# A change to a kernel

A Trainium2 kernel in raw Bass. Each change is traced through the code before it is run; then its result is given, and at the end why.

## The inputs

From the reference program:

~~~python
D_MODEL = 2048
BATCH = 1
SEQ = 256
DEPTH = 1
N_META = 16
BLOCK = 128
PAD = BLOCK - N_META
ATT_WIDTH = D_MODEL // 2
ATT_HEAD_DIM = 64
ATT_Q_HEADS = ATT_WIDTH // ATT_HEAD_DIM
ATT_KV_HEADS = 2
ATT_GROUP = ATT_Q_HEADS // ATT_KV_HEADS
ATT_KV_WIDTH = ATT_KV_HEADS * ATT_HEAD_DIM
WINDOW = 128
ROPE_THETA = 10000.0
RET_WIDTH = D_MODEL - ATT_WIDTH
RET_HEAD_DIM = 256
RET_HEADS = RET_WIDTH // RET_HEAD_DIM
MIX_WIDTH = ATT_WIDTH + RET_WIDTH
SPLITS = [ATT_WIDTH,
          ATT_WIDTH + ATT_KV_WIDTH,
          ATT_WIDTH + 2 * ATT_KV_WIDTH,
          ATT_WIDTH + 2 * ATT_KV_WIDTH + RET_WIDTH,
          ATT_WIDTH + 2 * ATT_KV_WIDTH + 2 * RET_WIDTH,
          ATT_WIDTH + 2 * ATT_KV_WIDTH + 3 * RET_WIDTH]
IN_COLS = ATT_WIDTH + 2 * ATT_KV_WIDTH + 4 * RET_WIDTH
PEER_HEADS = 8
PEER_N_KEYS = 128
PEER_N_EXPERTS = PEER_N_KEYS * PEER_N_KEYS
PEER_D_KEY = 256
PEER_HALF = PEER_D_KEY // 2
PEER_TOPK = 16
PEER_TOKEN_BLOCK = 128
LN_EPS = 1e-5
def setup_inputs(seed: int = 0) -> dict:
    key = jax.random.key(seed)
    ks = jax.random.split(key, 16)
    nrm = lambda k, shape: jax.random.normal(k, shape, jnp.float32)
    x = nrm(ks[0], (BATCH, SEQ, D_MODEL))
    meta_tokens = nrm(ks[1], (N_META, D_MODEL))
    ln_in_g = 1.0 + 0.02 * nrm(ks[2], (D_MODEL,))
    ln_in_b = 0.02 * nrm(ks[3], (D_MODEL,))
    beta = DEEPNORM_BETA
    col_scale = jnp.concatenate([
        jnp.ones((ATT_WIDTH + ATT_KV_WIDTH,), jnp.float32),
        jnp.full((ATT_KV_WIDTH,), beta, jnp.float32),
        jnp.ones((2 * RET_WIDTH,), jnp.float32),
        jnp.full((RET_WIDTH,), beta, jnp.float32),
        jnp.ones((RET_WIDTH,), jnp.float32)])
    w_in = nrm(ks[4], (DEPTH, D_MODEL, IN_COLS)) * (D_MODEL ** -0.5) * col_scale
    att_sinks = 0.5 * nrm(ks[5], (DEPTH, ATT_Q_HEADS))
    w_out = nrm(ks[6], (DEPTH, MIX_WIDTH, D_MODEL)) * (MIX_WIDTH ** -0.5) * beta
    ln_mix_g = 1.0 + 0.02 * nrm(ks[7], (DEPTH, D_MODEL))
    ln_mix_b = 0.02 * nrm(ks[8], (DEPTH, D_MODEL))
    peer_wq = nrm(ks[9], (DEPTH, D_MODEL, PEER_HEADS * PEER_D_KEY)) * (D_MODEL ** -0.5)
    peer_subkeys = nrm(ks[10], (DEPTH, PEER_HEADS, 2, PEER_N_KEYS, PEER_HALF)) * (PEER_HALF ** -0.5)
    peer_u = nrm(ks[11], (DEPTH, PEER_N_EXPERTS, D_MODEL)) * (D_MODEL ** -0.5)
    peer_v = nrm(ks[12], (DEPTH, PEER_N_EXPERTS, D_MODEL)) * beta
    ln_ffn_g = 1.0 + 0.02 * nrm(ks[13], (DEPTH, D_MODEL))
    ln_ffn_b = 0.02 * nrm(ks[14], (DEPTH, D_MODEL))
    return {"x": x, "meta_tokens": meta_tokens, "ln_in_g": ln_in_g, "ln_in_b": ln_in_b,
            "w_in": w_in, "att_sinks": att_sinks, "w_out": w_out,
            "ln_mix_g": ln_mix_g, "ln_mix_b": ln_mix_b,
            "peer_wq": peer_wq, "peer_subkeys": peer_subkeys, "peer_u": peer_u, "peer_v": peer_v,
            "ln_ffn_g": ln_ffn_g, "ln_ffn_b": ln_ffn_b}
def setup_inputs(seed=0):
    import zlib
    import numpy as np
    out = dict(_drawn_inputs(seed))
    spreads = {}
    factors = {'att_sinks': 8.0, 'ln_ffn_g': 2.779, 'ln_ffn_b': 2.788}
    for name, (base, spread) in spreads.items():
        noise = np.random.default_rng([zlib.crc32(name.encode()), seed]).standard_normal(out[name].shape)
        drawn = base * np.exp(spread * noise) if base else spread * noise
        out[name] = __import__('jax').numpy.asarray(drawn.astype(out[name].dtype))
    for name, factor in factors.items():
        out[name] = (out[name] * factor).astype(out[name].dtype)
    return out
~~~

## The kernel

This version passes the check below. Parts that the changes do not touch are left out, as marked.

~~~python
import math
from contextlib import ExitStack
import concourse.bass as bass
from concourse import mybir
F32 = mybir.dt.float32
F32R = mybir.dt.float32r
U32 = mybir.dt.uint32
ALU = mybir.AluOpType
ACT = mybir.ActivationFunctionType
AX = mybir.AxisListType
P = 128
D = 2048
KC = D // P
META = 16
TILES = 2
TOK = TILES * P
KEYS = META + TOK
GCOLS = 512
QK = 4
QUARTERS = KC // QK
NRAW, NSPLIT = 2, 3
AQ_HEADS, AHD = 16, 64
RET_HEADS, RHD = 4, 256
COL_AK = AQ_HEADS * AHD
COL_RET = COL_AK + 4 * AHD
# ... lines 26 to 37 stand in the diff
C_DECAY = C_MASK + 144 + 256
C_END = C_DECAY + RET_HEADS * 2 * TOK
def projection_groups():
    groups = [("aq", 0, 512, (0, 1)), ("aq", 512, 512, (0, 1)), ("akv", COL_AK, 256, (0, 1, 2))]
    width = RET_HEADS * RHD
    for pair in range(2):
        for n, kind in enumerate(("rq", "rk", "rv", "rg")):
# ... lines 45 to 47 left out
GROUPS = projection_groups()
def schedule():
    rope = lambda g: [("rope", g, b) for b in GROUPS[g][3]]
    copy = lambda g: [("copy", g, b) for b in GROUPS[g][3]]
# ... lines 52 to 67 left out
class Plan:
    def __init__(self):
# ... lines 70 to 80 left out
        def tile(key, engines):
            self.unit[key] = len(self.readers)
            self.readers.append(tuple(engines))
        for job in SCHED:
# ... lines 85 to 99 left out
                    tile(("ps", job[1], b), ("act",))
# ... lines 101 to 115 left out
        self.freed = []
        for who in self.readers:
# ... lines 118 to 121 left out
            self.freed.append(now)
PLAN = Plan()
def build(nc, x, meta, ln_in_g, ln_in_b, w_in, sinks, w_out, ln_mix_g, ln_mix_b, wq, subkeys,
          peer_u, peer_v, ln_ffn_g, ln_ffn_b, consts, ident_c, iota_c, out):
    with ExitStack() as ctx:
        sem = lambda name: ctx.enter_context(nc.semaphore(name))
        def at(name, shape, offset, dt=F32):
# ... lines 129 to 135 stand in the diff
        ids = small("ids", [TILES, PICKS], U32)
        gates = small("gates", [TILES, PICKS])
        sc2 = small("sc2", [P])
# ... lines 139 to 145 stand in the diff
        r_hT = r_stream + 4 * (4 * TOK + 4 * KEYS + 5 * GCOLS)
        r_work = r_hT + 4 * KC * KEYS
        r_qT = r_work + 8 * KB
        r_rest = r_qT + 8 * KB
        r_hT_lo = r_rest
# ... lines 151 to 176 left out
        work = at("work", [8 * TOK], r_work)
        prob = work[:, :].rearrange("p (h k) -> p h k", h=8)
        qT = at("qT", [8, TOK], r_qT)
        stage = at("stage", [2, GCOLS], r_misc)
        pT = at("pT", [2, 4, P], r_misc + 4 * KB)
        kT = at("kT", [2, KEYS], r_misc + 8 * KB)
# ... lines 183 to 193 stand in the diff
        pj = [psum(f"pj{i}") for i in range(4)]
        tb = [psum(f"tb{i}") for i in range(2)]
        db = [psum(f"db{i}") for i in range(2)]
        consts_in = sem("consts_in")
        x_in = [sem(f"x_in{i}") for i in range(3)]
        gb_in = sem("gb_in")
        raw_in = [sem(f"raw_in{i}") for i in range(NRAW)]
        hi_done = sem("hi_done")
        lo_done = {"pool": sem("lo_done_pool"), "dve": sem("lo_done_dve")}
        w_used = sem("w_used")
        saved, back = sem("saved"), sem("back")
        tables_in = sem("tables_in")
        pj_full = sem("pj_full")
        pj_read = {"dve": sem("pj_read_dve"), "act": sem("pj_read_act")}
        t_full, t_hi = sem("t_full"), sem("t_hi")
        t_read = {"dve": sem("t_read_dve"), "act": sem("t_read_act")}
        d_full, d_read = sem("d_full"), sem("d_read")
        stage_full = sem("stage_full")
        dve_step = sem("dve_step")
        act_step = sem("act_step")
        norm_var, norm_sd = sem("norm_var"), sem("norm_sd")
        ln_part, ln_done = sem("ln_part"), sem("ln_done")
# ... lines 216 to 222 stand in the diff
            half = AHD // 2 if kind[0] == "a" else RHD // 2
            o = (C_ROPE_A if kind[0] == "a" else C_ROPE_R) + b * 2 * half
            return consts_sb[0:n, o:o + half], consts_sb[0:n, o + half:o + 2 * half]
        mask = [consts_sb[:, C_MASK:C_MASK + 144], consts_sb[:, C_MASK + 144:C_MASK + 400]]
# ... lines 227 to 238 left out
        def wait_used(eng, n):
# ... lines 240 to 242 left out
            else:
                eng.wait_ge(w_used, group * (QUARTERS - 1) + q + 1)
        def lo_by(n):
            return "dve" if n >= first_out + 7 and n % 2 else "pool"
        def wait_split(eng, n):
            eng.wait_ge(lo_done[lo_by(n)], sum(lo_by(m) == lo_by(n) for m in range(n + 1)))
        def split_rest(eng, n):
            cols = loads[n][2]
            eng.tensor_tensor(w_lo[:, n % NSPLIT, :, 0:cols], w_raw[:, n % NRAW, :, 0:cols],
                              w_hi[:, n % NSPLIT, :, 0:cols].bitcast(F32), ALU.subtract).then_inc(lo_done[lo_by(n)], 1)
        def wait_t_read(eng, t):
# ... lines 254 to 266 stand in the diff
        sv, si, sif = by_key(0), by_key(1).bitcast(U32), by_key(2)
# ... lines 268 to 277 stand in the diff
            sp.dma_start(h[:, 0, :], x[0:P, :]).then_inc(x_in[0], 16)
            sp.dma_start(h[:, 1, :], x[P:TOK, :]).then_inc(x_in[1], 16)
            sp.dma_start(gb[:, 0, :], ln_in_g.partition_broadcast(P)).then_inc(gb_in, 16)
# ... lines 281 to 287 stand in the diff
                    wait_split(sp, n - NRAW)
                sp.dma_start(w_raw[:, n % NRAW, :, 0:cols],
                             src[q * QK * P:(q + 1) * QK * P, c0:c0 + cols]
                             .rearrange("(k p) c -> p k c", p=P)).then_inc(raw_in[n % NRAW], 16)
                if n == NRAW + NSPLIT - 1:
                    sp.wait_ge(ln_part, 4 * TILES)
                    sp.wait_ge(ln_done, 1)
                    sp.dma_start(consts_sb[:, :], consts).then_inc(tables_in, 16)
                    for tile in range(TILES):
                        sp.dma_start(h_saved[tile * P:(tile + 1) * P, :], h[:, tile, :]).then_inc(saved, 16)
                if n == first_out + NSPLIT + 2:
                    sp.wait_ge(d_full, PLAN.d[("retO", 3)][0] + 1)
                    sp.wait_ge(ret_gated, 4)
                    sp.wait_ge(saved, 32)
                    for tile in range(TILES):
                        sp.dma_start(h[:, tile, :], h_saved[tile * P:(tile + 1) * P, :]).then_inc(back, 16)
                    sp.dma_start(gb[:, 0, :], ln_mix_g.partition_broadcast(P)).then_inc(gb_in, 16)
                    sp.dma_start(gb[:, 1, :], ln_mix_b.partition_broadcast(P)).then_inc(gb_in, 16)
                if n >= first_wq and n % QUARTERS == QUARTERS - 1:
                    sub = (n - first_wq) // QUARTERS
                    if sub:
                        sp.wait_ge(t_full, PLAN.t[("subT", sub - 1)][0] + 1)
# ... lines 310 to 323 stand in the diff
            def unit_bank(u):
                if u >= 4:
                    for e, n in PLAN.freed[u - 4].items():
                        pe.wait_ge(pj_read[e], n)
                return pj[u % 4]
# ... lines 329 to 356 left out
            for job in SCHED:
# ... lines 358 to 384 left out
                elif kind == "rope":
# ... lines 386 to 389 left out
                    src = stage[:, PLAN.stage[job] % 2, :]
# ... lines 391 to 411 left out
                elif kind == "attO":
# ... lines 413 to 426 left out
                    for pair, t in enumerate(PLAN.t[job]):
                        bank = t_bank(t)
                        for e in range(2):
                            src = prob[:, 2 * pair + e, :]
# ... lines 431 to 516 left out
                elif kind == "ps":
                    tile = job[1]
                    if tile == 0:
                        pe.wait_ge(pj_read["act"], PLAN.freed[PLAN.unit[("pq", 3, 3)]]["act"])
                        wait_t_read(pe, PLAN.t[("subT", 3)][0])
                    for b in range(4):
                        bank = unit_bank(PLAN.unit[("ps", tile, b)])
# ... lines 524 to 526 left out
                                                    skT[:, m, :], start=True, stop=True)
                        last.then_inc(pj_full, 1)
            pe.wait_ge(alpha_ready, 1)
# ... lines 530 to 550 stand in the diff
            def link(ins):
                steps[0] += 1
                ins.then_inc(act_step, 1)
                act.wait_ge(act_step, steps[0])
            def norm_sqrt(n):
# ... lines 556 to 565 stand in the diff
                    act.wait_ge(raw_in[n % NRAW], 16 * (n // NRAW + 1))
                    if n >= NSPLIT:
                        wait_used(act, n - NSPLIT)
                    cols = loads[n][2]
                    nc.scalar.copy(w_hi[:, n % NSPLIT, :, 0:cols], w_raw[:, n % NRAW, :, 0:cols]).then_inc(hi_done, 1)
                    rounded[0] = n + 1
            for job in SCHED:
# ... lines 573 to 597 left out
                elif kind == "rope":
# ... lines 599 to 608 left out
                    src = tb[t % 2][:, 0:nch * n].rearrange("p (c n) -> p c n", c=nch)
# ... lines 610 to 639 left out
                elif kind == "attO":
                    _, g, tile = job
                    n0 = META if tile == 0 else P
                    for pair, t in enumerate(PLAN.t[job]):
                        act.wait_ge(t_full, t + 1)
                        src = tb[t % 2][:, :].rearrange("p (e k n) -> p e k n", e=2, k=2)
# ... lines 646 to 666 left out
                elif kind == "pq":
                    for b in range(4):
                        u = PLAN.unit[("pq", job[1], b)]
                        act.wait_ge(pj_full, u + 1)
                        nc.scalar.copy(pqT[:, 4 * job[1] + b, :], pj[u % 4][:, 0:TOK]).then_inc(pj_read["act"], 1)
# ... lines 672 to 703 stand in the diff
            nc.vector.tensor_scalar_add(rstd[0:n, 0, tiles], mv[0:n, tiles, 1], LN_EPS).then_inc(norm_var, 1)
            nc.vector.wait_ge(norm_sd, number + 1)
            link(nc.vector.reciprocal(rstd[0:n, 1, tiles], rstd[0:n, 0, tiles]))
        def norm_columns(parts, gain_bias, done):
            for dst, src, n, tile, cols in parts:
                last = nc.vector.scalar_tensor_tensor(out=dst, in0=src, scalar=mv[0:n, tile, 0:1],
                                                      in1=gain_bias[0:n, 0, cols], op0=ALU.subtract, op1=ALU.mult)
            link(last)
            for dst, src, n, tile, cols in parts:
                nc.vector.scalar_tensor_tensor(out=dst, in0=dst, scalar=rstd[0:n, 1, tile:tile + 1],
                                               in1=gain_bias[0:n, 1, cols], op0=ALU.mult, op1=ALU.add).then_inc(done, 1)
        @block.vector
        def _(dve):
            def picks(tile, part):
                if part == 0:
# ... lines 719 to 725 stand in the diff
                    link(nc.vector.match_replace(sc2[:, :], sv[:, m, 0:8], s3[:, m, :], -3e38))
                    link(nc.vector.max(sv[:, m, 8:16], sc2[:, :]))
# ... lines 728 to 768 stand in the diff
                a, b = r(ropeA), r(ropeB)
                s4 = src.rearrange("p (a s c) -> p a s c", a=heads, s=2)
                nc.vector.tensor_tensor(a, s4, bc(cos), ALU.mult)
                ins = nc.vector.tensor_tensor(b, s4, bc(sin), ALU.mult)
                ins.then_inc(pj_read["dve"], 1)
                return a, b
            def ln_rest(t, part, src):
                dve.wait_ge(t_hi, PLAN.t_split[t] + 1)
                nc.vector.tensor_tensor(hT_lo[part], src, hT[part].bitcast(F32), ALU.subtract).then_inc(t_read["dve"], 1)
# ... lines 778 to 784 left out
            for job in SCHED:
# ... lines 786 to 790 left out
                if kind == "ln" and job[1] == "meta":
                    t = PLAN.t[job][0]
                    part = (slice(None), slice(None), slice(TOK, KEYS))
                    ln_rest(t, part, tb[t % 2][:, 0:KC * META].rearrange("p (k n) -> p k n", k=KC))
                elif kind == "ln":
# ... lines 796 to 806 left out
                    def rests(q):
                        for tile in range(TILES):
                            t = PLAN.t[job][TILES * q + tile]
                            part = (slice(None), slice(4 * q, 4 * q + 4), slice(*spots[tile]))
                            ln_rest(t, part, tb[t % 2][:, :].rearrange("p (k n) -> p k n", k=4))
                    for q in range(4):
                        cols = slice(512 * q, 512 * q + 512)
# ... lines 814 to 825 left out
                elif kind == "retT":
                    t = PLAN.t[job][0]
                    part = (slice(None), slice(8 + 2 * job[1], 10 + 2 * job[1]), slice(None))
# ... lines 829 to 861 left out
                elif kind == "attS":
# ... lines 863 to 870 left out
                    for i, d in enumerate(PLAN.d[job]):
                        dve.wait_ge(d_full, d + 1)
                        h0 = 4 * (i // 2) + i % 2
# ... lines 874 to 890 left out
                elif kind == "attO":
# ... lines 892 to 894 left out
                    part = (slice(None), slice(4 * g, 4 * g + 4), slice(tile * P, (tile + 1) * P))
                    src = db[d % 2][:, :].rearrange("p (c n) -> p c n", c=4)
# ... lines 897 to 911 left out
                elif kind == "retO":
# ... lines 913 to 934 left out
                    nc.vector.tensor_tensor(gated[:, :, :], gated[:, :, :],
                                            rg[:, :, (hd % 2) * RHD:(hd % 2 + 1) * RHD], ALU.mult).then_inc(ret_gated, 1)
                elif kind == "out" and job[3] == QUARTERS:
# ... lines 938 to 940 left out
                    for b in range(TILES):
                        u = PLAN.unit[("out", g, b)]
                        dve.wait_ge(pj_full, u + 1)
                        hs = h[:, b, g * GCOLS:(g + 1) * GCOLS]
                        nc.vector.scalar_tensor_tensor(out=hs, in0=hs, scalar=ALPHA, in1=pj[u % 4][:, :],
# ... lines 946 to 985 stand in the diff
                if lo_by(n) == "pool":
# ... lines 987 to 1011 stand in the diff
    c = np.zeros((P, C_END), f)
    for b, first in ((0, META), (1, META + P), (2, 0)):
        pos = (first + np.arange(P)).astype(f)
        for dh, o in ((AHD, C_ROPE_A), (RHD, C_ROPE_R)):
            inv = f(10000.0) ** (-np.arange(0, dh, 2, dtype=f) / f(dh))
# ... lines 1017 to 1021 left out
    for o, lo, keys, tile in ((C_MASK, 0, META + P, 0), (C_MASK + META + P, META, TOK, 1)):
        diff = (META + tile * P + i) - (lo + np.arange(keys)[None, :])
        c[:, o:o + keys] = np.where((diff >= 0) & (diff < 128), 0.0, NEG)
    q = np.arange(TOK)[None, :]
    for hd in range(RET_HEADS):
        g = 1.0 - 2.0 ** (-5.0 - hd)
        own = np.where(q - i >= 0, g ** np.maximum(q - i, 0).astype(np.float64), 0.0)
        met = g ** (q + META - i).astype(np.float64)
# ... lines 1030 to 1036 stand in the diff
    import concourse.bacc as bacc
    from concourse.bass_utils import run_bass_kernel_spmd
    nc = bacc.Bacc("TRN2", target_bir_lowering=False, num_devices=1)
    consts, ident, iota = constants()
    given = {
        "x": np.asarray(x)[0], "meta": meta_tokens, "ln_in_g": ln_in_g, "ln_in_b": ln_in_b,
# ... lines 1043 to 1058 left out
~~~

## The check

Each version is built for the chip and then run in the instruction-level simulator with its race detector on. The run must end, and the outputs must be finite and agree with the reference within bounds. A version can fail by a data race, a semaphore race, a deadlock, NaN or inf, wrong values, a read of memory that it has not written, or a refusal by the build. The simulator fills memory that was never written with NaN and refuses most reads of bytes that still belong to an earlier tile. The race detector takes semaphore waits and drains, with what follows from them, as order. Queue order serves between TensorE's matmuls and transposes, except in the row-tile case below; on another engine it does not order a compute instruction's write after an earlier compute instruction's read, whatever the distance. It also counts as data races, when nothing orders them, two engines on one PSUM bank and 32-partition quadrant, reads included; two matmuls from different row tiles of one tiling mode into one bank and quadrant; and two Pool instructions in which different Q7 cores both read or both write the same 16 partitions, the cores being counted from each operand's start partition. A wait on an engine's compute instruction covers its earlier compute instructions. Most reads of SBUF or PSUM bytes last written under another tensor's name are refused, padding included.

## Change 1, to the kernel above

~~~diff
--- before.py
+++ after.py
@@ -26,12 +26,19 @@
 LN_EPS = 1e-5
 ALPHA = 2.0 ** 0.25
 NEG = -1e30
-NORM_TILES = (TILES, 1, TILES, 1, 1)
+NORM_TILES = (TILES, 1, TILES, TILES)
 PH, TOPK, NKEY = 8, 16, 128
 PICKS = PH * TOPK
+PARTS = PH
+SLOTS = 4
 OCT = 8
-STEPS = PICKS // OCT
-PARTS = 4
+TURNS = TOPK // OCT
+GROUP = 4
+PAIR = GROUP // 2
+BANKS = 4
+ROUNDS = P // (BANKS * GROUP)
+FILLS = BANKS * 2
+V_RAW, V_SPLIT = 4, 2
 C_ROPE_A = 0
 C_ROPE_R = C_ROPE_A + 3 * 64
 C_MASK = C_ROPE_R + 3 * 256
@@ -129,7 +136,7 @@
             return nc.alloc_sbuf_tensor_at(name, [P] + shape, dt, offset=offset)
         small = lambda name, shape, dt=F32: ctx.enter_context(nc.sbuf_tensor(name, [P] + shape, dt))
         ident = small("ident", [P])
-        iota16 = small("iota16", [TOPK])
+        iota = small("iota", [P])
         stats = small("stats", [TILES, 4, 6])
         mv = small("mv", [TILES, 2])
         rstd = small("rstd", [2, TILES])
@@ -139,7 +146,9 @@
         sink = small("sink", [AQ_HEADS])
         mx = small("mx", [4, 8])
         gn = small("gn", [2, TILES])
-        dot, ga, wg = small("dot", [OCT]), small("ga", [OCT]), small("wg", [OCT])
+        gsum = small("gsum", [2, PH])
+        dot = small("dot", [OCT])
+        lot = small("lot", [3, BANKS * GROUP])
         idq = small("idq", [2, OCT], U32)
         KB = 1024
         r_stream = -(-nc.sbuf_base // 32) * 32
@@ -183,11 +192,23 @@
         av = at("av", [3, P], r_misc + 8 * KB + 8 * KEYS)
         sT = at("sT", [5 * P], r_misc + 8 * KB + 8 * KEYS + 12 * P)
         gated = at("gated", [TILES, RHD], r_misc + 8 * KB + 8 * KEYS + 32 * P)
-        U = at("U", [OCT, D], r_rest)
-        V = at("V", [OCT, D], r_rest + 64 * KB)
-        diag = at("diag", [OCT, P], r_rest + 128 * KB)
-        gb_last = at("gb_last", [2, D], r_rest + 132 * KB)
-        alphaI = at("alphaI", [P], r_rest + 148 * KB)
+        r_tail = r_rest + 4 * NKEY * TOK
+        grid = at("grid", [NKEY, TOK], r_rest)
+        U = [at(f"U{i}", [D], r) for i, r in enumerate((r_hT, r_hT + 8 * KB, r_tail, r_tail + 8 * KB))]
+        hot = at("hot", [2, 2, PAIR, P], r_tail + 16 * KB)
+        turned = at("turned", [3, P], r_tail + 20 * KB)
+        cand = at("cand", [256], r_tail + 22 * KB)
+        eq = at("eq", [256], r_tail + 23 * KB)
+        alphaI = at("alphaI", [P], r_tail + 20 * KB + 12 * P)
+        halves = at("halves", [TILES, 2, PICKS], r_stream + 16 * KB)
+        dots = at("dots", [TILES * PICKS], r_hT + 16 * KB)
+        v_raw = [at(f"v_raw{i}", [D], r) for i, r in enumerate((r_work, r_qT, r_tail, r_tail + 8 * KB))]
+        v_hi = [at(f"v_hi{i}", [D], r, F32R) for i, r in enumerate((r_hT, r_stream))]
+        v_lo = [at(f"v_lo{i}", [D], r + 8 * KB, F32R) for i, r in enumerate((r_hT, r_stream))]
+        g_hi = at("g_hi", [V_SPLIT, TOK], r_tail + 16 * KB, F32R)
+        g_lo = at("g_lo", [V_SPLIT, TOK], r_tail + 18 * KB, F32R)
+        gb_last = at("gb_last", [2, D], r_rest)
+        result = at("result", [TILES, D], r_rest + 16 * KB)
         h_saved = nc.dram_tensor("h_saved", (TOK, D), F32, kind="Internal").ap()
         def psum(name, dt=F32):
             return ctx.enter_context(nc.psum_tensor(name, [P, 512], dt))
@@ -216,7 +237,7 @@
         soft_max, soft_exp, soft_prob = sem("soft_max"), sem("soft_exp"), sem("soft_prob")
         ret_gated = sem("ret_gated")
         gate_ready, keys_taken = sem("gate_ready"), sem("keys_taken")
-        sub_in, gvar, gsd = sem("sub_in"), sem("gvar"), sem("gsd")
+        gvar, gsd = sem("gvar"), sem("gsd")
         picks_ready = sem("picks_ready")
         fexp_in, fexp_out = sem("fexp_in"), sem("fexp_out")
         def rope_tab(kind, b, n):
@@ -254,13 +275,17 @@
             last, count = PLAN.t_read[t]
             eng.wait_ge(t_read[last], count)
         sub_in_q = [sem(f"sub_in{i}") for i in range(4)]
-        u_in = [sem(f"u_in{i}") for i in range(OCT)]
-        v_in = [sem(f"v_in{i}") for i in range(OCT)]
-        u_free, v_free = sem("u_free"), sem("v_free")
+        u_in = [sem(f"u_in{i}") for i in range(SLOTS)]
+        u_free = sem("u_free")
         ids_staged = sem("ids_staged")
         slot_seen = sem("slot_seen")
-        dots, gelus, weights, diags = sem("dots"), sem("gelus"), sem("weights"), sem("diags")
-        alpha_ready = sem("alpha_ready")
+        dots_kept, lot_taken = sem("dots_kept"), sem("lot_taken")
+        gelus, weights, weights_t, turned_ready = sem("gelus"), sem("weights"), sem("weights_t"), sem("turned_ready")
+        hot_full, hot_used = sem("hot_full"), sem("hot_used")
+        grid_full, grid_read = sem("grid_full"), sem("grid_read")
+        alpha_ready, seeded = sem("alpha_ready"), sem("seeded")
+        v_in = [sem(f"v_in{i}") for i in range(V_RAW)]
+        v_rounded, v_split, v_used = sem("v_rounded"), sem("v_split"), sem("v_used")
         out_done = sem("out_done")
         acc = [tb + db, pj]
         by_key = lambda n: qT[:, n, :].rearrange("p (m k) -> p m k", m=16)
@@ -268,10 +293,7 @@
         fv = qT[:, 3, 0:PICKS].rearrange("p (m k) -> p m k", m=8)
         fi = qT[:, 3, PICKS:].bitcast(U32).rearrange("p (m k) -> p m k", m=8)
         by_half = lambda n: qT[:, n, :].rearrange("p (s m k) -> p s m k", s=2, m=8)
-        fab, fabf, ex = by_half(4).bitcast(U32), by_half(5), by_half(6)
-        gsum = qT[:, 7, 0:16].rearrange("p (s m) -> p s m", s=2)
-        cand = at("cand", [8, 16, 16], r_hT)
-        eq = at("eq", [8, 16, 16], r_hT + 8 * KB)
+        fab, fabf = by_half(4).bitcast(U32), by_half(5)
         block = ctx.enter_context(nc.Block())
         @block.sync
         def _(sp):
@@ -281,7 +303,7 @@
             sp.dma_start(gb[:, 1, :], ln_in_b.partition_broadcast(P)).then_inc(gb_in, 16)
             sp.dma_start(ident[:, :], ident_c).then_inc(consts_in, 16)
             sp.dma_start(xm, meta).then_inc(x_in[2], 16)
-            sp.dma_start(iota16[:, :], iota_c).then_inc(consts_in, 16)
+            sp.dma_start(iota[:, :], iota_c).then_inc(consts_in, 16)
             sp.dma_start(sink[:, :], sinks.partition_broadcast(P)).then_inc(consts_in, 16)
             for n, (src, c0, cols, q) in enumerate(loads):
                 if n >= NRAW:
@@ -310,14 +332,28 @@
                     else:
                         sp.wait_ge(pj_full, PLAN.unit[("out", 3, 1)] + 1)
                     sp.dma_start(subn[:, :, :], subkeys[:, 4 * sub:4 * sub + 4, :]).then_inc(sub_in_q[sub], 16)
-            sp.wait_ge(pj_full, len(PLAN.freed))
-            sp.dma_start(gb_last[:, 0, :], ln_ffn_g.partition_broadcast(P)).then_inc(gb_in, 16)
-            sp.dma_start(gb_last[:, 1, :], ln_ffn_b.partition_broadcast(P)).then_inc(gb_in, 16)
+            def load_chunk(c, k):
+                sp.dma_start(v_raw[k][:, :], peer_v[bass.ts(c, P), :]).then_inc(v_in[k], 16)
+            for k in range(V_RAW):
+                if k == 0:
+                    sp.wait_ge(picks_ready, TILES * PARTS)
+                if k == 2:
+                    sp.wait_ge(u_free, SLOTS + TILES * PICKS)
+                load_chunk(k, k)
+            for first, end in ((1, 16), (16, NKEY // V_RAW)):
+                with sp.Fori(first, end) as i:
+                    for k in range(V_RAW):
+                        sp.wait_ge(v_split, (i - 1) * V_RAW + k + 1)
+                        load_chunk(i * V_RAW + k, k)
+                if first == 1:
+                    sp.wait_ge(v_split, 16)
+                    sp.dma_start(gb_last[:, 0, :], ln_ffn_g.partition_broadcast(P)).then_inc(gb_in, 16)
+                    sp.dma_start(gb_last[:, 1, :], ln_ffn_b.partition_broadcast(P)).then_inc(gb_in, 16)
             for tile in range(TILES):
                 for half in range(2):
                     cols = slice(half * D // 2, (half + 1) * D // 2)
                     sp.wait_ge(ln_part, 4 * (2 * TILES + tile) + 2 * half + 2)
-                    sp.dma_start(out[tile * P:(tile + 1) * P, cols], h[:, tile, cols]).then_inc(out_done, 16)
+                    sp.dma_start(out[tile * P:(tile + 1) * P, cols], result[:, tile, cols]).then_inc(out_done, 16)
             sp.wait_ge(out_done, 32 * TILES)
         @block.tensor
         def _(pe):
@@ -530,21 +566,50 @@
             for e in ("act", "dve"):
                 pe.wait_ge(t_read[e], max(n for last, n in PLAN.t_read if last == e))
             pe.wait_ge(d_read, sum(map(len, PLAN.d.values())))
+            pe.wait_ge(pj_read["act"], PLAN.freed[-1]["act"])
+            def seed(tile, c):
+                return nc.tensor.matmul(acc[tile][c][:, :], alphaI[:, :], h[:, tile, c * 512:(c + 1) * 512],
+                                        start=True, stop=False, skip_group_check=True)
             for tile in range(TILES):
                 if tile == 1:
-                    pe.wait_ge(pj_read["act"], PLAN.freed[-1]["act"])
-                for c in range(4):
-                    nc.tensor.matmul(acc[tile][c][:, :], alphaI[:, :], h[:, tile, c * 512:(c + 1) * 512],
-                                     start=True, stop=False, skip_group_check=True)
-                with pe.Fori(0, STEPS) as i:
-                    n = i + tile * STEPS
-                    pe.wait_ge(diags, n + 1)
-                    for k in range(OCT):
-                        pe.wait_ge(v_in[k], (n + 1) * 16)
-                        for c in range(4):
-                            last = nc.tensor.matmul(acc[tile][c][:, :], diag[:, k, :], V[:, k, c * 512:(c + 1) * 512],
+                    for c in (0, 2, 3):
+                        seed(0, c)
+                pe.wait_ge(weights, tile + 1)
+                bank = acc[0][1]
+                for s_, src in enumerate((halves[:, tile, 0, :], halves[:, tile, 1, :],
+                                          dots[:, tile * PICKS:(tile + 1) * PICKS])):
+                    last = nc.tensor.transpose(bank[:, s_ * P:(s_ + 1) * P], src, ident[:, :])
+                last.then_inc(weights_t, 1)
+                with pe.Fori(0, ROUNDS) as i:
+                    r = i + tile * ROUNDS
+                    for b in range(BANKS):
+                        pe.wait_ge(grid_read, r * BANKS + b + 1)
+                        for f in range(2):
+                            pe.wait_ge(hot_full, r * FILLS + 2 * b + f + 1)
+                            for j in range(PAIR):
+                                o = (PAIR * f + j) * P
+                                last = nc.tensor.matmul(pj[b][:, o:o + P], hot[:, f, 1, j, :], hot[:, f, 0, j, :],
+                                                        start=True, stop=True)
+                            last.then_inc(hot_used, 1)
+            pe.wait_ge(turned_ready, TILES)
+            pe.wait_ge(grid_read, BANKS + TILES * ROUNDS * BANKS)
+            seed(0, 1)
+            for c in range(4):
+                last = seed(1, c)
+            last.then_inc(seeded, 1)
+            def chunk(c, k):
+                pe.wait_ge(v_split, c + 1)
+                for tile in range(TILES):
+                    cols = slice(tile * P, (tile + 1) * P)
+                    for n in range(4):
+                        d = slice(n * 512, (n + 1) * 512)
+                        for g, v in ((g_hi, v_hi), (g_hi, v_lo), (g_lo, v_hi)):
+                            last = nc.tensor.matmul(acc[tile][n][:, :], g[:, k, cols], v[k][:, d],
                                                     start=False, stop=False, skip_group_check=True)
-                        last.then_inc(v_free, 1)
+                last.then_inc(v_used, 1)
+            with pe.Fori(0, NKEY // V_SPLIT) as i:
+                for k in range(V_SPLIT):
+                    chunk(i * V_SPLIT + k, k)
         @block.scalar
         def _(act):
             steps = [0]
@@ -556,10 +621,9 @@
                 act.wait_ge(norm_var, n + 1)
                 sd = rstd[:, 0, 0:NORM_TILES[n]]
                 nc.scalar.activation(sd, sd, ACT.Sqrt).then_inc(norm_sd, 1)
-            def gate_exp(tile, part):
-                act.wait_ge(fexp_in, tile * PARTS + part + 1)
-                quarter = gates[:, tile, part * PICKS // PARTS:(part + 1) * PICKS // PARTS]
-                nc.scalar.activation(quarter, quarter, ACT.Exp).then_inc(fexp_out, 1)
+            def gate_exp(tile):
+                act.wait_ge(fexp_in, (tile + 1) * PARTS)
+                nc.scalar.activation(gates[:, tile, :], gates[:, tile, :], ACT.Exp).then_inc(fexp_out, 1)
             rounded = [0]
             def round_weights(until):
                 for n in range(rounded[0], min(until, len(loads))):
@@ -672,32 +736,71 @@
                 elif kind == "ps":
                     tile = job[1]
                     if tile == 1:
-                        for part in range(PARTS):
-                            gate_exp(0, part)
                         act.wait_ge(keys_taken, PARTS)
                     for b in range(4):
                         u = PLAN.unit[("ps", tile, b)]
                         act.wait_ge(pj_full, u + 1)
                         nc.scalar.copy(work[:, b * 512:(b + 1) * 512], pj[u % 4][:, :]).then_inc(pj_read["act"], 1)
-            for tile in range(TILES):
-                for part in range(PARTS if tile == 0 else 1):
-                    steps_here = STEPS // PARTS if tile == 0 else STEPS
-                    with act.Fori(0, steps_here) as i:
-                        n = i + tile * STEPS + part * steps_here
-                        act.wait_ge(u_free, (n + 2) * OCT)
-                        nc.scalar.activation(ga[:, :], dot[:, :], ACT.Gelu).then_inc(gelus, 1)
-                    if tile == 0:
-                        gate_exp(1, part)
-                norm_sqrt(3 + tile)
+            def turn_over(tile):
+                act.wait_ge(dots_kept, (tile + 1) * PARTS * TURNS)
+                d = dots[:, tile * PICKS:(tile + 1) * PICKS]
+                nc.scalar.activation(d, d, ACT.Gelu).then_inc(gelus, 1)
+                act.wait_ge(weights_t, tile + 1)
+                nc.scalar.copy(turned[:, :, :], acc[0][1][:, 0:3 * P].rearrange("p (s t) -> p s t", s=3)
+                               ).then_inc(turned_ready, 1)
+            def copy_grids(r, tile, first):
+                for b in range(BANKS):
+                    act.wait_ge(hot_used, 2 + r * FILLS + 2 * b + 2)
+                    nc.scalar.copy(grid[:, :, bass.ds(first + b * GROUP, GROUP)].rearrange("p a t -> p t a"),
+                                   pj[b][:, :].rearrange("p (t a) -> p t a", t=GROUP)).then_inc(grid_read, 1)
+            gate_exp(0)
+            turn_over(0)
+            for r in range(ROUNDS):
+                if r == ROUNDS - 2:
+                    gate_exp(1)
+                copy_grids(r, 0, r * BANKS * GROUP)
+            turn_over(1)
+            with act.Fori(0, ROUNDS) as i:
+                copy_grids(i + ROUNDS, 1, i * (BANKS * GROUP) + P)
+            def round_chunk(c, k, again=True):
+                act.wait_ge(v_in[k], (c // V_RAW + 1 if isinstance(c, int) else c[1] + 1) * 16)
+                n = c if isinstance(c, int) else c[0]
+                if again:
+                    act.wait_ge(v_used, n - 1)
+                nc.scalar.copy(v_hi[k % V_SPLIT][:, :], v_raw[k][:, :])
+                nc.scalar.copy(g_hi[:, k % V_SPLIT, :], grid[:, bass.ds(n, 1), :].rearrange("p a t -> p (a t)")
+                               ).then_inc(v_rounded, 1)
+            for k in range(V_RAW):
+                if k == 1:
+                    act.wait_ge(seeded, 1)
+                round_chunk(k, k, k >= V_SPLIT)
+            with act.Fori(1, NKEY // V_RAW) as i:
+                for k in range(V_RAW):
+                    round_chunk((i * V_RAW + k, i), k)
+            norm_sqrt(3)
         dve_steps = [0]
         def link(ins):
             dve_steps[0] += 1
             ins.then_inc(dve_step, 1)
             nc.vector.wait_ge(dve_step, dve_steps[0])
-        def norm_rows(number, n=P, first=0):
+        def take_lot(eng, r, i):
+            eng.tensor_copy(lot[:, :, :], turned[:, :, bass.ts(i, BANKS * GROUP)]).then_inc(lot_taken, 1)
+            eng.wait_ge(lot_taken, r + 1)
+        def fill_hot(eng, r, f):
+            eng.wait_ge(hot_used, r * FILLS + f + 1)
+            if eng is nc.gpsimd:
+                nc.gpsimd.sem_inc(slot_seen, 1)
+            for j in range(PAIR):
+                one = lambda s: lot[:, s, f * PAIR + j:f * PAIR + j + 1]
+                eng.tensor_scalar(hot[:, f % 2, 0, j, :], iota[:, :], one(0), None, ALU.is_equal)
+                last = eng.tensor_scalar(hot[:, f % 2, 1, j, :], iota[:, :], one(1), one(2), ALU.is_equal, ALU.mult)
+            last.then_inc(hot_full, 1)
+            if f == FILLS - 1:
+                eng.wait_ge(hot_full, (r + 1) * FILLS)
+        def norm_rows(number, n=P):
             tiles = slice(0, NORM_TILES[number])
             for tile in range(NORM_TILES[number]):
-                last = nc.vector.bn_aggr(mv[0:n, tile, :], stats[0:n, first + tile, :, :].rearrange("p a b -> p (a b)"))
+                last = nc.vector.bn_aggr(mv[0:n, tile, :], stats[0:n, tile, :, :].rearrange("p a b -> p (a b)"))
             link(last)
             if n < P:
                 link(nc.vector.memset(rstd[:, 0, tiles], 1.0))
@@ -719,7 +822,7 @@
                     dve.wait_ge(pj_read["act"], PLAN.freed[PLAN.unit[("ps", tile, 3)]]["act"])
                 n = tile * PARTS + part
                 s3 = work[:, :].rearrange("p (m n) -> p m n", m=16)
-                m0, m1 = 4 * part, 4 * part + 4
+                m0, m1 = 2 * part, 2 * part + 2
                 for m in range(m0, m1):
                     link(nc.vector.max(sv[:, m, 0:8], s3[:, m, :]))
                     nc.vector.max_index(si[:, m, 0:8], sv[:, m, 0:8], s3[:, m, :])
@@ -728,41 +831,38 @@
                     link(nc.vector.max_index(si[:, m, 8:16], sv[:, m, 8:16], sc2[:, :]))
                 nc.vector.tensor_copy(sif[:, m0:m1, :], si[:, m0:m1, :]).then_inc(keys_taken, 1)
                 dve.wait_ge(keys_taken, n + 1)
-                h0, h1 = 2 * part, 2 * part + 2
-                halves_of = lambda t: t[:, m0:m1, :].rearrange("p (m s) k -> p m s k", s=2)
-                grid = [P, 2, 16, 16]
-                svp, sifp = halves_of(sv), halves_of(sif)
-                c, e = cand[:, h0:h1, :, :], eq[:, h0:h1, :, :]
-                link(nc.vector.tensor_tensor(c, svp[:, :, 0, :].unsqueeze(3).to_broadcast(grid),
-                                             svp[:, :, 1, :].unsqueeze(2).to_broadcast(grid), ALU.add))
-                cflat, eflat = c.rearrange("p m a b -> p m (a b)"), e.rearrange("p m a b -> p m (a b)")
-                for m in range(2):
-                    best, where = fv[:, h0 + m, :], fi[:, h0 + m, :]
-                    link(nc.vector.max(best[:, 0:8], cflat[:, m, :]))
-                    nc.vector.max_index(where[:, 0:8], best[:, 0:8], cflat[:, m, :])
-                    link(nc.vector.match_replace(eflat[:, m, :], best[:, 0:8], cflat[:, m, :], -3e38))
-                    link(nc.vector.max(best[:, 8:16], eflat[:, m, :]))
-                    link(nc.vector.max_index(where[:, 8:16], best[:, 8:16], eflat[:, m, :]))
-                gv = gates[:, tile, :].rearrange("p (m k) -> p m k", m=8)[:, h0:h1, :]
-                nc.vector.tensor_tensor(gv, fv[:, h0:h1, :], fv[:, h0:h1, 0:1].to_broadcast([P, 2, 16]),
+                m = part
+                a, b = sv[:, m0, :], sv[:, m0 + 1, :]
+                square = [P, 16, 16]
+                c2, e2 = (t[:, :].rearrange("p (a b) -> p a b", a=16) for t in (cand, eq))
+                link(nc.vector.tensor_tensor(c2, a.unsqueeze(2).to_broadcast(square),
+                                             b.unsqueeze(1).to_broadcast(square), ALU.add))
+                best, where = fv[:, m, :], fi[:, m, :]
+                link(nc.vector.max(best[:, 0:8], cand[:, :]))
+                nc.vector.max_index(where[:, 0:8], best[:, 0:8], cand[:, :])
+                link(nc.vector.match_replace(eq[:, :], best[:, 0:8], cand[:, :], -3e38))
+                link(nc.vector.max(best[:, 8:16], eq[:, :]))
+                link(nc.vector.max_index(where[:, 8:16], best[:, 8:16], eq[:, :]))
+                nc.vector.tensor_tensor(by_pick(gates[:, tile, :])[:, m, :], best, best[:, 0:1].to_broadcast([P, TOPK]),
                                         ALU.subtract).then_inc(fexp_in, 1)
-                nc.vector.tensor_single_scalar(fab[:, 0, h0:h1, :], fi[:, h0:h1, :], 4, ALU.logical_shift_right)
-                link(nc.vector.tensor_single_scalar(fab[:, 1, h0:h1, :], fi[:, h0:h1, :], 15, ALU.bitwise_and))
-                link(nc.vector.tensor_copy(fabf[:, :, h0:h1, :], fab[:, :, h0:h1, :]))
+                nc.vector.tensor_single_scalar(fab[:, 0, m, :], where, 4, ALU.logical_shift_right)
+                link(nc.vector.tensor_single_scalar(fab[:, 1, m, :], where, 15, ALU.bitwise_and))
+                link(nc.vector.tensor_copy(fabf[:, :, m, :], fab[:, :, m, :]))
+                sub = [by_pick(halves[:, tile, s, :])[:, m, :] for s in range(2)]
                 for s in range(2):
-                    link(nc.vector.tensor_tensor(e, fabf[:, s, h0:h1, :].unsqueeze(3).to_broadcast(grid),
-                                                 iota16[:, :].unsqueeze(1).unsqueeze(1).to_broadcast(grid),
-                                                 ALU.is_equal))
-                    link(nc.vector.tensor_tensor(e, e, sifp[:, :, s, :].unsqueeze(2).to_broadcast(grid), ALU.mult))
-                    link(nc.vector.reduce_sum(ex[:, s, h0:h1, :], e, AX.X))
-                link(nc.vector.scalar_tensor_tensor(
-                    out=ids[:, tile, :].rearrange("p (m k) -> p m k", m=8)[:, h0:h1, :], in0=ex[:, 0, h0:h1, :],
-                    scalar=float(NKEY), in1=ex[:, 1, h0:h1, :], op0=ALU.mult, op1=ALU.add))
-                dve.wait_ge(fexp_out, n + 1)
-                link(nc.vector.reduce_sum(gsum[:, 0, h0:h1], gv, AX.X))
-                link(nc.vector.reciprocal(gsum[:, 1, h0:h1], gsum[:, 0, h0:h1]))
-                nc.vector.tensor_tensor(gv, gv, gsum[:, 1, h0:h1].unsqueeze(2).to_broadcast([P, 2, 16]),
-                                        ALU.mult).then_inc(picks_ready, 1)
+                    link(nc.vector.tensor_tensor(e2, fabf[:, s, m, :].unsqueeze(2).to_broadcast(square),
+                                                 iota[:, 0:TOPK].unsqueeze(1).to_broadcast(square), ALU.is_equal))
+                    link(nc.vector.tensor_tensor(e2, e2, sif[:, m0 + s, :].unsqueeze(1).to_broadcast(square), ALU.mult))
+                    link(nc.vector.reduce_sum(sub[s], e2, AX.X))
+                nc.vector.scalar_tensor_tensor(out=by_pick(ids[:, tile, :])[:, m, :], in0=sub[0], scalar=float(NKEY),
+                                               in1=sub[1], op0=ALU.mult, op1=ALU.add).then_inc(picks_ready, 1)
+            by_pick = lambda t: t.rearrange("p (m k) -> p m k", m=PH)
+            def norm_gates(tile):
+                dve.wait_ge(fexp_out, tile + 1)
+                gv = by_pick(gates[:, tile, :])
+                link(nc.vector.reduce_sum(gsum[:, 0, :], gv, AX.X))
+                link(nc.vector.reciprocal(gsum[:, 1, :], gsum[:, 0, :]))
+                link(nc.vector.tensor_tensor(gv, gv, gsum[:, 1, :].unsqueeze(2).to_broadcast([P, PH, TOPK]), ALU.mult))
             def rope(src, dst, heads, half, cos, sin, n, twice):
                 r = lambda a: a[0:n, 0:heads * 2 * half].rearrange("p (a s c) -> p a s c", a=heads, s=2)
                 bc = lambda tab: tab.unsqueeze(1).unsqueeze(1).to_broadcast([n, heads, 2, half])
@@ -946,40 +1046,55 @@
                                                        op0=ALU.mult, op1=ALU.add).then_inc(pj_read["dve"], 1)
                         dve.wait_ge(pj_read["dve"], PLAN.freed[u]["dve"])
                         link(nc.vector.bn_stats(stats[:, b, g, :], hs))
-                elif kind == "ps" and job[1] == 0:
-                    for part in range(PARTS):
-                        picks(0, part)
-            dve.wait_ge(pj_full, len(PLAN.freed))
+            picks(0, 0)
+            picks(0, 1)
             nc.vector.tensor_scalar_mul(alphaI[:, :], ident[:, :], ALPHA).then_inc(alpha_ready, 1)
+            for j in range(TILES * PARTS):
+                tile = j // PARTS
+                with dve.Fori(0, TURNS) as i:
+                    n = i + j * TURNS
+                    for k in range(OCT):
+                        dve.wait_ge(u_in[k % SLOTS], (n * (OCT // SLOTS) + k // SLOTS + 1) * 16)
+                        row = U[k % SLOTS][:, :]
+                        nc.vector.tensor_tensor_reduce(out=row, in0=row, in1=h[:, tile, :], scale=1.0, scalar=0.0,
+                                                       op0=ALU.mult, op1=ALU.add,
+                                                       accum_out=dot[:, k:k + 1]).then_inc(u_free, 1)
+                    dve.wait_ge(u_free, (n + 1) * OCT + SLOTS)
+                    nc.vector.tensor_copy(dots[:, bass.ts(n, OCT)], dot[:, :]).then_inc(dots_kept, 1)
+                    dve.wait_ge(dots_kept, n + 1)
+                if j % PARTS == PARTS - 2:
+                    norm_gates(tile)
+                if j % PARTS == PARTS - 1:
+                    dve.wait_ge(gelus, tile + 1)
+                    d = dots[:, tile * PICKS:(tile + 1) * PICKS]
+                    nc.vector.tensor_tensor(d, d, gates[:, tile, :], ALU.mult).then_inc(weights, 1)
+                if j + 2 < TILES * PARTS:
+                    picks(*divmod(j + 2, PARTS))
+            dve.wait_ge(turned_ready, 2)
+            with dve.Fori(0, ROUNDS) as i:
+                take_lot(nc.vector, i + ROUNDS, i)
+                for f in range(FILLS):
+                    fill_hot(nc.vector, i + ROUNDS, f)
+            def split_chunk(c, k):
+                dve.wait_ge(v_rounded, c + 1)
+                nc.vector.tensor_tensor(v_lo[k % V_SPLIT][:, :], v_raw[k][:, :], v_hi[k % V_SPLIT][:, :].bitcast(F32),
+                                        ALU.subtract)
+                nc.vector.tensor_tensor(g_lo[:, k % V_SPLIT, :], grid[:, bass.ds(c, 1), :].rearrange("p a t -> p (a t)"),
+                                        g_hi[:, k % V_SPLIT, :].bitcast(F32), ALU.subtract).then_inc(v_split, 1)
+            with dve.Fori(0, NKEY // V_RAW) as i:
+                for k in range(V_RAW):
+                    split_chunk(i * V_RAW + k, k)
+            dve.wait_ge(v_used, NKEY)
             for tile in range(TILES):
-                for part in range(PARTS if tile == 0 else 1):
-                    steps_here = STEPS // PARTS if tile == 0 else STEPS
-                    with dve.Fori(0, steps_here) as i:
-                        step = i + part * steps_here
-                        n = step + tile * STEPS
-                        for k in range(OCT):
-                            dve.wait_ge(u_in[k], (n + 1) * 16)
-                            nc.vector.tensor_tensor_reduce(out=U[:, k, :], in0=U[:, k, :], in1=h[:, tile, :], scale=1.0,
-                                                           scalar=0.0, op0=ALU.mult, op1=ALU.add,
-                                                           accum_out=dot[:, k:k + 1]).then_inc(u_free, 1)
-                        dve.wait_ge(gelus, n + 1)
-                        nc.vector.tensor_tensor(wg[:, :], ga[:, :], gates[:, tile, bass.ts(step, OCT)],
-                                                ALU.mult).then_inc(weights, 1)
-                        dve.wait_ge(weights, n + 1)
-                        dve.wait_ge(v_free, (n + 1) * OCT)
-                        nc.vector.tensor_tensor(diag[:, :, :], ident[:, :].unsqueeze(1).to_broadcast([P, OCT, P]),
-                                                wg[:, :].unsqueeze(2).to_broadcast([P, OCT, P]), ALU.mult).then_inc(diags, 1)
-                    if tile == 0:
-                        picks(1, part)
-                dve.wait_ge(v_free, OCT * (1 + (tile + 1) * STEPS))
                 for c in range(4):
                     last = nc.vector.bn_stats(stats[:, tile, c, :], acc[tile][c][:, :])
-                link(last)
-                norm_rows(3 + tile, first=tile)
-                dve.wait_ge(gb_in, 96)
+            link(last)
+            norm_rows(3)
+            dve.wait_ge(gb_in, 96)
+            for tile in range(TILES):
                 for c in range(4):
                     cols = slice(512 * c, 512 * c + 512)
-                    norm_columns([(h[:, tile, cols], acc[tile][c][:, :], P, 0, cols)], gb_last, ln_part)
+                    norm_columns([(result[:, tile, cols], acc[tile][c][:, :], P, tile, cols)], gb_last, ln_part)
         @block.gpsimd
         def _(pool):
             for n in range(len(loads)):
@@ -987,25 +1102,31 @@
                     pool.wait_ge(hi_done, n + 1)
                     split_rest(nc.gpsimd, n)
             pool.wait_ge(pj_full, len(PLAN.freed))
-            nc.gpsimd.engine_nop().then_inc(u_free, OCT)
-            nc.gpsimd.engine_nop().then_inc(v_free, OCT)
-            for quarter in range(TILES * PARTS):
-                tile, part = divmod(quarter, PARTS)
-                pool.wait_ge(picks_ready, quarter + 1)
-                with pool.Fori(0, STEPS // PARTS // 2) as i:
-                    for turn in range(2):
-                        step = i * 2 + turn + part * (STEPS // PARTS)
-                        n = step + tile * STEPS
-                        nc.gpsimd.tensor_copy(idq[:, turn, :], ids[:, tile, bass.ts(step, OCT)]).then_inc(ids_staged, 1)
+            nc.gpsimd.engine_nop().then_inc(u_free, SLOTS)
+            nc.gpsimd.engine_nop().then_inc(hot_used, 2)
+            nc.gpsimd.engine_nop().then_inc(grid_read, BANKS)
+            ids_flat = ids[:, :, :].rearrange("p t n -> p (t n)")
+            for tile in range(TILES):
+                with pool.Fori(0, PARTS) as i:
+                    part = i + tile * PARTS
+                    pool.wait_ge(picks_ready, part + 1)
+                    for turn in range(TURNS):
+                        n = part * TURNS + turn
+                        nc.gpsimd.tensor_copy(idq[:, turn, :], ids_flat[:, bass.ts(n, OCT)]).then_inc(ids_staged, 1)
                         pool.wait_ge(ids_staged, n + 1)
-                        for table, slots, free, land in ((peer_u, U, u_free, u_in), (peer_v, V, v_free, v_in)):
-                            for k in range(OCT):
-                                pool.wait_ge(free, n * OCT + k + 1)
-                                nc.gpsimd.sem_inc(slot_seen, 1)
-                                nc.gpsimd.indirect_dma_start(
-                                    out=slots[:, k, :], out_offset=None, in_=table,
-                                    in_offset=bass.IndirectOffsetOnAxis(ap=idq[:, turn, k:k + 1], axis=0)
-                                ).then_inc(land[k], 16)
+                        for k in range(OCT):
+                            pool.wait_ge(u_free, n * OCT + k + 1)
+                            nc.gpsimd.sem_inc(slot_seen, 1)
+                            nc.gpsimd.indirect_dma_start(
+                                out=U[k % SLOTS][:, :], out_offset=None, in_=peer_u,
+                                in_offset=bass.IndirectOffsetOnAxis(ap=idq[:, turn, k:k + 1], axis=0)
+                            ).then_inc(u_in[k % SLOTS], 16)
+                        if tile == 1:
+                            if turn == 0:
+                                pool.wait_ge(turned_ready, 1)
+                                take_lot(nc.gpsimd, i, i)
+                            for f in range(FILLS // TURNS):
+                                fill_hot(nc.gpsimd, i, turn * (FILLS // TURNS) + f)
 def constants():
     import numpy as np
     f = np.float32
@@ -1030,7 +1151,7 @@
         o = C_DECAY + hd * 2 * TOK
         c[:, o:o + TOK] = own * RHD ** -0.5
         c[:, o + TOK:o + 2 * TOK] = met * RHD ** -0.5
-    return c, np.eye(P, dtype=f), np.tile(np.arange(TOPK, dtype=f), (P, 1))
+    return c, np.eye(P, dtype=f), np.tile(np.arange(P, dtype=f), (P, 1))
 def kernel(x, meta_tokens, ln_in_g, ln_in_b, w_in, att_sinks, w_out, ln_mix_g, ln_mix_b,
            peer_wq, peer_subkeys, peer_u, peer_v, ln_ffn_g, ln_ffn_b):
     import numpy as np
~~~

### Trace

1. Hunks in order.
- Constants: PARTS 4→8, four U slots, TURNS 2, ROUNDS 8, FILLS 8, NORM_TILES with four entries.
- Smalls: `iota` of 128, `gsum`, `lot`; `ga` and `wg` gone.
- Addresses: `grid`, `U0..3`, `hot`, `turned`, `cand`, `eq`, `alphaI`, `halves`, `dots`, `v_raw/v_hi/v_lo`, `g_hi/g_lo`, `gb_last`, `result`.
- Semaphores for the new stages.
- SP: streams peer_v chunks and stores `result`.
- PE: transposes, one-hot products, seeds, chunk matmuls.
- ACT: whole-tile Exp and Gelu, grid copies, rounding.
- DVE: picks per head, dots, second-tile hots, splits, final norm.
- Pool: U gathers plus first-tile hots.
- `constants` returns a wider iota.

2. Space. From `r_stream`: 18688 (stream) + 17408 (hT) + 16384 (work, qT) + 131072 (`grid`) + 24576 (tail, to the end of `eq`) = 208128. Smalls: 512+512+192+16+16+1024+1024+512+64+128+16+64+32+192+64 = 4368, or 4416 with 32-byte padding. The sum is 212544 against about 208 KiB (about 212,800), leaving about 300 bytes. This needs `h` inside the stream area. Its allocation is left out, but `h_saved`/`back` reload it only after the retention buffers are finished, and `round_chunk` waits for `seeded` exactly before `v_hi[1]` at `r_stream`. That reading is consistent.

3. Overlaps. U0/U1 fill r_hT+0..16K and `dots` takes the last 1024 of 17408. `hot` is 2·2·2·128·4 = 4096, up to tail+20K; `turned` takes 1536; `alphaI` follows with 512; `cand` is at 22K and `eq` at 23K. `halves` is 2048 at r_stream+16K, ending at 18432 < 18688, above `h` and `v_lo[1]`. No live pair collides.

4. Does dropping `dve.wait_ge(pj_full, len(PLAN.freed))` expose anything? `alphaI` now runs while tile 1's "ps" matmuls may still read pqT and skT; `picks(0,0)` and `picks(0,1)` could do so before. The writes go to qT (as before), `halves`, and r_rest+149.5K..152K. Where pqT and skT lie is left out; no printed line puts them there. This stays an unclosed risk. U and `dots` are safe: Pool waits for all `pj_full` before gathering.

5. Gather ring. Gather g waits `u_free >= g+1` with 4 preset: g=0..3 go at once, g=4 needs one reduction, g=255 needs 252, so gather 251 (same slot) has been read. DVE waits `(n*2 + k//4 + 1)*16` on `u_in[k%4]`: n=0,k=4 gives 32; n=31,k=7 gives 1024. Only one DMA per semaphore is in flight. `idq[:, turn]` is rewritten at turn n after `u_free >= 8n`, meaning 8n-4 reductions, which covers every gather of turn n-2.

6. Does the order deadlock early? ACT's tile-1 "ps" waits `keys_taken >= 8`, reached by `picks(0,7)` after j=5. Those trips need only gathers; Pool's `pj_full` needs PE, whose four tile-1 banks are freed by ACT's tile-0 copies. At j=6 `norm_gates(0)` waits for `fexp_out` 1; ACT's `gate_exp(0)` needs `fexp_in` 8, already given. `picks(1,0)` then waits for ACT's copies, which are free to run. At j=7 Gelu waits `dots_kept` 16, and DVE then supplies `weights` 1.

7. Middle: Pool part 8 issues turn 0's gathers, then waits `turned_ready` 1, which needs only weights 1, PE and ACT. ACT at r=6 waits `fexp_in` 16, from `picks(1,7)` after j=13. Part 13's turn 1 gathers follow round 5's first four fills; banks there need copies of round 4, already passed. So j=13 proceeds. `norm_gates(1)` at j=14 then finds the Exp. `turn_over(1)` follows round 7 and `dots_kept` 32; DVE at j=15 waits for that Gelu. No cycle is found.

8. Hot buffers. Fill f of round r waits `hot_used >= 8r+f+1`, preset 2: fill 0 needs 1, fill 2 needs 3 (one used), fill 7 of round 15 needs 128. PE waits `hot_full >= 8r+2b+f+1`. PE's bank b waits `grid_read >= 4r+b+1`, preset 4, so round 1 bank 0 needs one copy. ACT waits `2+8r+2b+2`, after both fills. PE and ACT therefore never share a pj bank. The presets come from Pool before its first fill or gather, so other increments cannot come ahead of them.

9. `lot` and `turned`: Pool waits `hot_full` at the round's end before rewriting `lot`. DVE starts after `turned_ready` 2, issued by ACT after round 7's copies (`hot_used` 66), so Pool's reads are over. ACT rewriting `turned` is covered by the same wait. PE's second transposes into tb1 follow `grid_read` 32, a copy issued on ACT after its first read of tb1. `seed(0, 1)` waits `turned_ready` 2.

10. Values. `hot[...,1]` is stationary and marks the second key with the weight; `hot[...,0]` marks the first. Output is [second, first], and `grid[p, a, t]` takes it as "p (t a)". Ids are first·128+second, so chunk c = a and row p match `peer_v[bass.ts(c, P), :]`. Repeated experts sum. All 128 a and 256 tokens are written: 16 rounds × 4 banks × 4 tokens. Each bank is seeded once with `start=True`; `seed(0,1)` comes after the transposes. The new F32R operands are written under F32R names by ACT and DVE. DMA and Pool touch no PSUM.

11. V stream. v_raw 0/1 (work, qT) wait `picks_ready` 16; 2/3 wait `u_free` 260. Reload of chunk 4i+k waits `v_split >= 4(i-1)+k+1`: i=1,k=0 needs 1, i=31,k=3 needs 124. ACT's read precedes DVE's through `v_rounded`. ACT waits `v_used >= n-1`: n=2 needs 1, n=127 needs 126. Chunk 0 overwrites U0 and `hot` after `hot_used` 130, which is after every reduction and product. Chunk 1 overwrites `h` after `seeded`. `v_in` wait is 16(i+1).

12. Tail. `gb_last` overlays grid chunks 0..15, loaded after `v_split` 16; `gb_in` totals 96. `result` overlays chunks 16..31 after `v_used` 128. `norm_rows(3)` covers two tiles and ACT answers with `norm_sqrt(3)`. `ln_part` starts at 16, so SP's waits 18, 20, 22, 24 match one increment per column piece.

13. DVE picks. Each head uses `link` between `cand`, `eq`, `best` and `where`; `max_index` without a link is covered by the next linked instruction. The gate subtraction writes `gates` with `fexp_in`, and Exp waits for all eight. `by_pick` is defined before the first call. `dot` is rewritten only after `dots_kept`. Scalar pairs in `tensor_scalar` are both F32, so they have the same dtype, as the Trainium skill's VectorE page on two [P,1] scalars requires.

14. Forecast: pass. The riskiest new access is ACT's and DVE's overwrite of the `h`, U and `hot` areas by v and g pieces, closed by `act.wait_ge(seeded, 1)` and the last `hot_used` wait. What remains open is the early `cand`/`alphaI` write beside unseen pqT/skT addresses (a race if they overlap), and then the space margin of about 300 bytes.

Verdict before the run: it passes the check (chance of passing: 77 in 100).

### Result

The version failed with a data race.

~~~text
RaceCondition: Single-core race (core 0)
READ(grid_76) without proper synchronization with prior op WRITE(grid_76) which is Activation instruction #289, but this READ is only synchronized with Activation instructions through #288.
Prior Instruction I-4378 : ACT TensorCopy out=[dt.float32@grid_76_set:R[Activation_tmp_4385][[32768, 128], [1, 4], [256, 128]]] in=[dt.float32@pj0_set:[[512, 128], [1, 512]]]  update:S[grid_read]++1
Current Instruction I-4421 : ACT TensorCopy out=[dt.float32r@g_hi_96_set:[[512, 128], [1, 256]]] in=[dt.float32@grid_76_set:[[32768, 128], [1, 256]]]  update:S[v_rounded]++1
~~~

## Trying a fix

The message names two ACT copies: I-4378 (#289) writes `grid` from `pj0`; I-4421 reads `grid` into offset 0 of `g_hi`. That is chunk 0 in the new `round_chunk`. Chunk 0 waits only for `v_in[0]`, and each chunk reads tokens of every round. ACT's last copy wait, `hot_used` 130, implies PE passed `grid_read` 64: Pool's preset 4 plus 60 copies, so rounds 0 to 14. Round 15's copy from `pj[0]` is the first uncovered one, matching #289 against #288; its other three are open too. ACT's queue order does not cover the read. A repair can wait for 4 + 64 = 68 on ACT before chunk 0. After the copy loop is the one place needed: chunk 1 has `seeded`, and DVE's reads follow `v_rounded`.

~~~diff
--- before.py
+++ after.py
@@ -763,4 +763,5 @@
             with act.Fori(0, ROUNDS) as i:
                 copy_grids(i + ROUNDS, 1, i * (BANKS * GROUP) + P)
+            act.wait_ge(grid_read, BANKS + TILES * ROUNDS * BANKS)
             def round_chunk(c, k, again=True):
                 act.wait_ge(v_in[k], (c // V_RAW + 1 if isinstance(c, int) else c[1] + 1) * 16)
~~~

All 64 copies precede the wait and Pool gives its 4 early, so 68 is reached exactly, no increment follows it, and no cycle forms. Chunk 0's read is then ordered after every grid write, and `v_rounded` carries that to DVE. No space changes. The remaining risk is a second fault in the peer_v stream or the tail, where the reuse of U, `hot`, `h` and `grid` recounts as covered; a pass is likelier than not. Chance of passing: 83 in 100.

The patched version passed the check.

The pass confirms the wait for 68 and shows no second fault in this check; the patched version was not run on a chip. The patch cures the fault, since all 64 `grid` copies have completed before chunk 0 is read. It orders one thing more than the fault needs: chunk 0's `v_hi` copy, which reads no `grid`, now waits too, though a wait between the two copies of `round_chunk` would have spared it.

## Why change 1 failed

The deciding rule comes from the check: waits and drains make order, and the place in the Activation queue alone did not cover a read after the same engine's write. Before the change ACT had no `grid` to read back: its Gelu read `dot`, which DVE wrote, behind a `u_free` wait.

Harm on a chip is unclear. The Trainium skill's VectorE page reports stale same-engine reads, including one ScalarE case between consecutive instructions. Here the `v_hi` copy, and for the named write three more grid copies, stand between; the skill reports, for DVE, that one intervening op removes the staleness.

The trace in hindsight. The gap is in step 11. It paired `v_hi`/`v_raw` and the slot reuse with waits, but never asked what orders ACT's own read `grid[:, bass.ds(n, 1), :]` after ACT's own write in `copy_grids`. Step 10's count that all tokens of `grid` are written is true, but it says nothing about order. Step 14's forecast of a pass was wrong, and its list of what remained open left this read out.

Listing ACT's waits from the last `.then_inc(grid_read, 1)` to the first `g_hi` copy would have shown `v_in[0]` alone. The code elsewhere waits on its own engine's semaphore, as in `dve.wait_ge(dots_kept, n + 1)`.

Step 8's count of `hot_used` and `grid_read` holds and gives the reach of that last copy wait. The overlap risk left open in step 4 and the space margin are unchanged in the patched version, so neither made this check fail.

To carry over. When a stage on an engine other than TensorE reads a buffer that the same engine has written, find a wait or drain before the first read that orders it after the last write, directly or through what another engine has waited for. A wait that starts only at the second trip does not cover the first.
